# A change to a kernel

A Trainium2 kernel in raw Bass. Each change is traced through the code before it is run; then its result is given, and at the end why.

## The inputs

From the reference program:

~~~python
D_MODEL = 1024
BATCH = 1
SEQ = 256
DEPTH = 2
CHUNK = 64
N_A_LAYERS = max(1, DEPTH // 2)
N_B_LAYERS = DEPTH - N_A_LAYERS
N_HEADS = 16
HEAD_DIM = D_MODEL // N_HEADS
Q_BLOCK = 128
CONV_K = 31
N_EXPERTS = 16
N_GROUPS = 4
EXPERTS_PER_GROUP = N_EXPERTS // N_GROUPS
TOP_K = 2
D_EXPERT = D_MODEL
MOE_BLOCK = 256
ALPHA = (2.0 * DEPTH) ** 0.25
BETA = (8.0 * DEPTH) ** -0.25
LN_EPS = 1e-5
kernel_name = "yoco_conformer_fox_grouped_moe_deepnorm"
_drawn_inputs = setup_inputs
def setup_inputs(seed: int = 0) -> dict:
    key = jax.random.key(seed)
    ks = jax.random.split(key, 32)
    D, H, F, E = D_MODEL, N_HEADS, D_EXPERT, N_EXPERTS
    f32 = jnp.float32
    def nrm(i, shape, scale):
        return jax.random.normal(ks[i], shape, f32) * scale
    w_kvf = jnp.concatenate([
        nrm(20, (D, D), D ** -0.5),
        nrm(21, (D, D), BETA * D ** -0.5),
        nrm(22, (D, H), 0.1 * D ** -0.5)], axis=1)
    return {
        "x": nrm(0, (BATCH, SEQ, D), 1.0),
        "c": nrm(1, (BATCH, D), 1.0),
        "w_ada": nrm(2, (DEPTH, D, 6 * D), 0.1 * D ** -0.5),
        "b_ada": nrm(3, (DEPTH, 6 * D), 0.01),
        "ln_mix_g": 1.0 + nrm(4, (DEPTH, D), 0.02),
        "ln_mix_b": nrm(5, (DEPTH, D), 0.02),
        "ln_ffn_g": 1.0 + nrm(6, (DEPTH, D), 0.02),
        "ln_ffn_b": nrm(7, (DEPTH, D), 0.02),
        "w_pw1": nrm(8, (N_A_LAYERS, D, 2 * D), D ** -0.5),
        "b_pw1": nrm(9, (N_A_LAYERS, 2 * D), 0.01),
        "w_dw": nrm(10, (N_A_LAYERS, CONV_K, 1, D), CONV_K ** -0.5),
        "b_dw": nrm(11, (N_A_LAYERS, D), 0.01),
        "conv_ln_g": 1.0 + nrm(12, (N_A_LAYERS, D), 0.02),
        "conv_ln_b": nrm(13, (N_A_LAYERS, D), 0.02),
        "w_pw2": nrm(14, (N_A_LAYERS, D, D), BETA * D ** -0.5),
        "b_pw2": nrm(15, (N_A_LAYERS, D), 0.01),
        "w_ada_kv": nrm(16, (D, 2 * D), 0.1 * D ** -0.5),
        "b_ada_kv": nrm(17, (2 * D,), 0.01),
        "w_kvf": w_kvf,
        "b_f": 1.0 + 4.0 * jax.random.uniform(ks[23], (H,), f32),
        "w_q": nrm(24, (N_B_LAYERS, D, D), D ** -0.5),
        "w_o": nrm(25, (N_B_LAYERS, D, D), BETA * D ** -0.5),
        "router_w": nrm(26, (D, E), D ** -0.5),
        "router_b": nrm(27, (E,), 0.01),
        "w_gate": nrm(28, (DEPTH, E, D, F), D ** -0.5),
        "w_up": nrm(29, (DEPTH, E, D, F), D ** -0.5),
        "w_down": nrm(30, (DEPTH, E, F, D), BETA * F ** -0.5),
    }
def setup_inputs(seed=0):
    import zlib
    import numpy as np
    out = dict(_drawn_inputs(seed))
    spreads = {}
    factors = {'b_pw1': 3.617, 'conv_ln_g': 3.615, 'b_ada_kv': 4.046}
    for name, (base, spread) in spreads.items():
        noise = np.random.default_rng([zlib.crc32(name.encode()), seed]).standard_normal(out[name].shape)
        drawn = base * np.exp(spread * noise) if base else spread * noise
        out[name] = __import__('jax').numpy.asarray(drawn.astype(out[name].dtype))
    for name, factor in factors.items():
        out[name] = (out[name] * factor).astype(out[name].dtype)
    return out
~~~

## The kernel

This version passes the check below. Parts that the changes do not touch are left out, as marked.

~~~python
import collections
import math
from contextlib import ExitStack
import concourse.bass as bass
from concourse import mybir
F32 = mybir.dt.float32
I32 = mybir.dt.int32
ALU = mybir.AluOpType
ACT = mybir.ActivationFunctionType
AX = mybir.AxisListType
P = 128
BANK = 512
SLOTS = 32
STRIPS = 4
MOST_BLOCKS = 32
RING = 8
MASKED = -1e30
LN_EPS = 1e-5
def trunk_kernel(nc, x, c, w_ada, b_ada, ln_mix_g, ln_mix_b, ln_ffn_g, ln_ffn_b,
                 w_pw1, b_pw1, w_dw, b_dw, conv_ln_g, conv_ln_b, w_pw2, b_pw2,
                 w_ada_kv, b_ada_kv, w_kvf, b_f, w_q, w_o,
                 router_w, router_b, w_gate, w_up, w_down, out):
    DEPTH, E, D, F = w_gate.shape
    SEQ = x.shape[1]
    TAPS = w_dw.shape[1]
    HEADS = b_f.shape[0]
    HD = D // HEADS
    GROUPS, PER = 4, 4
    TT = SEQ // P
    KD = D // P
    KH = KD // 2
    HALF = D // 2
    PAD = TAPS - 1
    ALPHA = (2.0 * DEPTH) ** 0.25
    assert (D, F, TT, HD, E, DEPTH) == (1024, 1024, 2, 64, GROUPS * PER, 2)
    QUART = D // STRIPS
    NC = QUART // P
    assert HALF == BANK and SLOTS * STRIPS == P
    ROW_BA, ROW_BB, ROW_BDW, ROW_LNG, ROW_LNB = range(TAPS, TAPS + 5)
    NROWS = TAPS + 5
    FOURS = (TAPS + 3) // 4
    SHIFTED = SEQ + 4 * (FOURS - 1)
    ADA_G = 4
# ... lines 44 to 48 left out
    L_ADAKV = L_PW2 + 2
# ... lines 50 to 52 left out
    L_WK = L_ADA1_G1 + ADA_G
    L_WV = L_WK + 2
    L_WQ = L_WV + 2
    L_ADA1_G2 = L_WQ + 2
    L_WO = L_ADA1_G2 + ADA_G
    L_MOE1 = L_WO + 2
    LOADS = L_MOE1 + 6 * E
    EXTRA = 1
    home, earlier, visit, opens = [], [], [], {}
# ... lines 62 to 73 left out
        earlier.append(None if i in opens else last_in.get(s))
# ... lines 75 to 77 left out
    def frees(index):
        experts = sum(min(max(index + 1 - first, 0), 6 * E) for first in (L_MOE0, L_MOE1))
        of_expert = any(first <= index < first + 6 * E for first in (L_MOE0, L_MOE1))
        return of_expert, experts if of_expert else index + 1 - experts
    def halves(w):
        return w.rearrange("(h k p) f -> h p k f", h=2, p=P)
    def long_halves(w):
        return w.rearrange("(h p k) f -> h p k f", h=2, p=P)
# ... lines 86 to 98 left out
    ctx = ExitStack()
    with ctx:
        def sb(name, shape, dt=F32):
            return ctx.enter_context(nc.sbuf_tensor(name, shape, dt))
        def sem(name):
            return ctx.enter_context(nc.semaphore(name))
        def slot(index):
            return ring[:, home[index], :] if home[index] < RING else spare
# ... lines 107 to 122 left out
        before = sb("before", [P, P])
# ... lines 124 to 148 left out
        r_s = sb("r_s", [P, TT])
        r_n = sb("r_n", [P, E])
        r_start = sb("r_start", [P, E])
        r_all = sb("r_all", [P, 1])
        place = [sb(f"place{i}", [P, TT]) for i in range(2)]
        share = [sb(f"share{i}", [P, TT]) for i in range(2)]
        blocks_i = sb("blocks_i", [1, E + 1], I32)
        at = [0]
        def part(n, **kw):
            a = work[:, at[0]:at[0] + n]
            at[0] += n
            return a.rearrange(kw["to"], **{k: v for k, v in kw.items() if k != "to"}) if kw else a
        Xg = part(QUART)
        XT = part(QUART, to="p (c s) -> p c s", c=NC)
        hh = part(QUART)
        hhT = part(QUART, to="p (c s) -> p c s", c=NC)
        yb = part(QUART)
        G = part(TT * SLOTS, to="p (t s) -> p t s", t=TT)
        GW = [part(TT * P, to="p (t r s) -> p t r s", t=TT, r=STRIPS) for _ in range(2)]
        GWT = part(SEQ)
        r_over = part(E * SEQ // SLOTS, to="p (e m) -> p e m", e=E)
        r_before = part(E * E, to="p (e f) -> p e f", e=E)
        r_hit = part(TT * E, to="p (t e) -> p t e", t=TT)
        assert at[0] <= 7168 + KD * SEQ - EXTRA * KH * D
        spare = work[:, 7168 + KD * SEQ - KH * D:7168 + KD * SEQ]
        at[0] = 0
        U = part(KD * (SEQ + PAD + 1), to="p (k t) -> p k t", k=KD)
        CV = part(KD * SEQ, to="p (k t) -> p k t", k=KD)
        colrows = part(D)
        brow = part(D)
        SG = part(2 * SEQ, to="p (b t) -> p b t", b=2)
# ... lines 180 to 182 left out
        KT = part(KD * SEQ, to="p (k t) -> p k t", k=KD)
        QT = part(KD * SEQ, to="p (k t) -> p k t", k=KD)
        V = part(TT * D, to="p (t d) -> p t d", t=TT)
        fz = part(SEQ)
        fe = part(SEQ)
        fl = part(SEQ)
        nfc = part(SEQ)
        hflat = hs[:, :, :].rearrange("p t d -> p (t d)")
        PR = hflat[:, 0:1152].rearrange("p (b n) -> p b n", b=3)
        PRT = hflat[:, 1152:1920].rearrange("p (b n) -> p b n", b=2)
        at[0] = 3 * KD * SEQ
        ltok, fq, rmax, nmax, rsum, rinv = (part(TT * HEADS, to="p (t h) -> p t h", t=TT) for _ in range(6))
        PS = ctx.enter_context(nc.psum_tensor("PS", [P, 8, BANK], F32))
        B_GATE, B_UP, B_Y, B_M = 4, 5, 6, 7
        gate_ps, up_ps, X_ps, XT_ps = (PS[:, b, 0:QUART] for b in (4, 5, 6, 7))
        hhT_ps, y_ps, GWT_ps = gate_ps, up_ps, PS[:, 6, 0:SEQ]
        def sums(t, s):
            at = QUART * (STRIPS * t + s) if STRIPS == 2 else BANK * s + QUART * t
            return PS[:, at // BANK, at % BANK:at % BANK + QUART]
        landed = [sem(f"landed{i}") for i in range(RING + EXTRA)]
        half_free = sem("half_free")
# ... lines 204 to 264 left out
        sil_ready = sem("sil_ready")
        hh_ready = sem("hh_ready")
        hh_turned = sem("hh_turned")
        hhT_copied = sem("hhT_copied")
        GW_turned = sem("GW_turned")
        GWT_copied = sem("GWT_copied")
        down_half = sem("down_half")
        down_done = sem("down_done")
        none_pending = sem("none_pending")
        G_begun = sem("G_begun")
        GW_begun = sem("GW_begun")
        moved_on = sem("moved_on")
        counted = sem("counted")
        weighed = sem("weighed")
        sums_done = sem("sums_done")
        yb_copied = sem("yb_copied")
# ... lines 281 to 303 left out
        CONV_PE = (5, 6, 7)
        DVE_STEPS = (("u", 0), ("conv", (0,), 0, 11), ("u", 1), ("conv", (0, 1), (11, 0), 9), ("u", 2),
# ... lines 306 to 310 left out
        SHIFTS = 7
        def shifted(n):
            tile = hT[:, :, :].rearrange("p k t -> p (k t)")
            return tile[:, (n % SHIFTS) * SHIFTED:(n % SHIFTS + 1) * SHIFTED]
        def stacks(i):
            tile = hs[:, :, :].rearrange("p t d -> p (t d)")
            return tile[:, (i % 2) * D:(i % 2 + 1) * D].rearrange("p (g m c) -> p g m c", g=4, c=32)
        CONSTS = 26
        COLROWS = 16 * 5
        LATER = 16 * 9
        ROUTER = 16 * 6
        ROWS = 16 * 4
        SPREADS0 = 10
        COUNTED, WEIGHED = 6, 5
        block = ctx.enter_context(nc.Block())
        @block.sync
        def _(sp):
            def load(index, source):
                if index in opens:
                    sp.wait_ge(logits_done, opens[index] + 1)
                elif earlier[index] is not None:
                    of_expert, count = frees(earlier[index])
                    sp.wait_ge(expert_free if of_expert else half_free, count)
                where = slot(index)
                if len(source.shape) == 3:
                    where = where.rearrange("p (k f) -> p k f", k=source.shape[1])
                else:
                    where = where.rearrange("p (q c f) -> p q c f", q=source.shape[1], c=NC)
                sp.dma_start(where, source).then_inc(landed[home[index]], 16)
            def load_wide(index, w):
                for j in range(ADA_G):
                    load(index + j, w[j])
            def load_pair(index, w):
                for h in range(2):
                    load(index + h, w[h])
            def load_experts(index, l):
                for e in range(E):
                    for m, w in enumerate((gate_h, up_h, down_h)):
                        for h in range(2):
                            load(index + 6 * e + 2 * m + h, w[l * E + e, h])
            sp.dma_start(cact[:, :], c.rearrange("o (p k) -> (o p) k", p=P)).then_inc(c_in, 16)
            load_wide(L_ADA0_G0, wide_ada[0][0])
            load_wide(L_PW1, wide_pw1)
            load_wide(L_ADA0_G1, wide_ada[0][1])
            load_wide(L_ADA0_G2, wide_ada[0][2])
            load_pair(L_PW2, pw2_h)
            load_wide(L_ADAKV, wide_kv)
            load_wide(L_ADA1_G0, wide_ada[1][0])
            load_experts(L_MOE0, 0)
            load_wide(L_ADA1_G1, wide_ada[1][1])
            load_pair(L_WK, wk_h)
            load_pair(L_WV, wv_h)
            load_pair(L_WQ, wq_h)
            load_wide(L_ADA1_G2, wide_ada[1][2])
            load_pair(L_WO, wo_h)
            load_experts(L_MOE1, 1)
        @block.gpsimd
        def _(pool):
# ... lines 369 to 379 left out
            slots_i = hflat[:, 0:SLOTS].bitcast(I32)
            pool.iota(slots_i, [[1, SLOTS]], base=1, channel_multiplier=0).then_inc(consts, 1)
            limits_i = hflat[:, SLOTS:SLOTS + SEQ // SLOTS].bitcast(I32)
            pool.iota(limits_i, [[SLOTS, SEQ // SLOTS]], base=0, channel_multiplier=0).then_inc(consts, 1)
            pool.memset(ahead[:, :, :], float(SLOTS)).then_inc(consts, 1)
            for v in range(PER):
                last = pool.memset(later[:, :, v:v + 1], float(PER - 1 - v))
# ... lines 387 to 427 left out
            def pass_tiles_on(l):
                pool.wait_ge(routed, l + 1)
                for e in range(E):
                    blocks = pool.value_load(blocks_i[0:1, e:e + 1], min_val=1, max_val=SEQ // SLOTS)
                    pool.reg_add(n_pool, n_pool, blocks)
                    n = pool.snap(n_pool)
                    for used in (gate_half, gate_done, up_half, up_done, down_half, down_done):
                        pool.wait_ge(used, n)
                        pool.sem_inc(expert_free, 1)
# ... lines 437 to 444 left out
        def _(act):
            def load_bias(tile, w, n, signal):
                for q in range(4):
                    src = w.rearrange("(g q n) -> q g n", g=n, q=4)[q:q + 1]
                    act.dma_start(tile[32 * q:32 * q + 1, :, :], src).then_inc(signal, 16)
# ... lines 450 to 464 left out
            def copy_hT():
                for b in (0, 2):
                    act.wait_ge(h_turned, 4 * turned[0] + b + 1)
                    act.activation(hT[:, 2 * b:2 * b + 2, :], PS[:, b, :].rearrange("p (k t) -> p k t", k=2),
                                   ACT.Copy).then_inc(hT_copied, 1)
                turned[0] += 1
            norms = [0]
            def layer_norm_root():
# ... lines 473 to 477 left out
                for t in range(TT):
# ... lines 479 to 483 left out
                    else:
                        y, dst = PS[:, 2 * t:2 * t + 2, :].rearrange("p b n -> p (b n)"), hs[:, t, :]
                    act.activation(dst, y, ACT.Copy).then_inc(y_read, 1)
                for t in range(TT):
                    act.wait_ge(ln_var, norms[0] + 1)
                    act.activation(rstd[:, t:t + 1], mv[:, t, 1:2], ACT.Sqrt, bias=eps[:, 0:1]).then_inc(ln_sd, 1)
                    norms[0] += 1
            def moe(l):
                act.wait_ge(lmax_ready, l + 1)
                act.activation(r_ex[:, :, :], r_ex[:, :, :], ACT.Exp).then_inc(lexp_ready, 1)
                def take_x(n):
                    act.wait_ge(X_summed, n + l)
                    act.activation(Xg, X_ps, ACT.Copy).then_inc(X_copied, 1)
                def block_of(n):
                    act.wait_ge(gate_done, n)
                    act.activation(hh, gate_ps, ACT.Silu).then_inc(sil_ready, 1)
                    take_x(n + 1)
                    act.wait_ge(hh_turned, n)
                    act.activation(hhT.rearrange("p c s -> p (c s)"), hhT_ps, ACT.Copy).then_inc(hhT_copied, 1)
                    act.wait_ge(down_done, n)
                    act.activation(yb, y_ps, ACT.Copy).then_inc(yb_copied, 1)
                act.wait_ge(routed, l + 1)
                take_x(act.snap(n_act) + 1)
                blocks = act.value_load(blocks_i[0:1, E:E + 1], min_val=E, max_val=MOST_BLOCKS)
                with act.Fori(0, blocks):
                    block_of(act.snap(n_act) + 1)
                    act.reg_add(n_act, n_act, 1)
            n_act = ctx.enter_context(act.register("blocks_act"))
            act.reg_mov(n_act, 0)
            copy_hT()
            for f in range(KD):
                act.wait_ge(u_mm, f + 1)
                if f >= 2:
# ... lines 517 to 519 left out
            def take_shifted(n):
                act.wait_ge(u_shifted, n + 1)
                if n >= SHIFTS:
                    act.wait_ge(shift_used, n - SHIFTS + 1)
                act.activation(shifted(n), PS[:, 1 + n % 3, 0:SHIFTED], ACT.Copy).then_inc(shift_copied, 1)
            def take_conv(i):
                f = CONV_PE[i]
                act.wait_ge(shift_used, 4 * (i + 1))
                act.activation(CV[:, f, :], PS[:, f, 0:SEQ], ACT.Identity,
                               bias=colv[:, f, ROW_BDW:ROW_BDW + 1]).then_inc(conv_ready, 1)
# ... lines 530 to 549 left out
            for b in range(4):
                act.wait_ge(k_done, 1)
                act.activation(KT[:, 2 * b:2 * b + 2, :], PS[:, b, :].rearrange("p (k t) -> p k t", k=2),
                               ACT.Copy).then_inc(k_copied, 1)
            act.wait_ge(fz_ready, 1)
            act.activation(fe[0:HEADS, :], fe[0:HEADS, :], ACT.Exp, scale=-1.0).then_inc(fe_ready, 1)
# ... lines 556 to 558 left out
            for b in range(4):
                act.wait_ge(q_done, 1)
                act.activation(QT[:, 2 * b:2 * b + 2, :], PS[:, 4 + b, :].rearrange("p (k t) -> p k t", k=2),
                               ACT.Copy, scale=float(HD) ** -0.5).then_inc(q_copied, 1)
            def probs(h):
                act.wait_ge(nmax_ready, h + 1)
                act.activation(PR[:, h % 3, 0:P], PS[:, 4 + h % 2, 0:P], ACT.Exp, bias=nmax[:, 0, h:h + 1],
                               accum_out=rsum[:, 0, h:h + 1])
                act.activation(PR[:, h % 3, P:3 * P], PS[:, 4 + h % 2, P:3 * P], ACT.Exp,
                               bias=nmax[:, 1, h:h + 1], accum_out=rsum[:, 1, h:h + 1]).then_inc(exp_done, 1)
            def take_o(h):
                act.wait_ge(o_done, h + 1)
                r = HD * (h % 2)
                act.activation(hT[r:r + HD, h // 2, :], PS[r:r + HD, h % 2, 0:SEQ], ACT.Copy).then_inc(o_copied, 1)
            for i in range(HEADS + 3):
                if i < HEADS:
# ... lines 575 to 586 left out
        def _(pe):
            def quarter(index, k, n):
                return slot(index).rearrange("p (k f) -> p k f", k=n)[:, k, :]
            def arrived(index):
                pe.wait_ge(landed[home[index]], 16 * visit[index])
            owed = [0]
            def behind(ins):
                if owed[0]:
                    ins.then_inc(half_free, owed[0])
                    owed[0] = 0
            def ada_load(index, j, bank):
                arrived(index + j)
                for kk in range(2):
                    k = 2 * j + kk
                    for q in range(4):
                        last = pe.matmul(PS[32 * q:32 * q + 32, bank, :], crep[:, k, :],
                                         quarter(index + j, kk, 2)[:, q * BANK:(q + 1) * BANK],
                                         start=(k == 0), stop=(k == KD - 1), tile_position=(0, 32 * q))
                        if kk == q == 0:
                            behind(last)
                if j < ADA_G - 1:
                    last.then_inc(half_free, 1)
                else:
                    last.then_inc(ada_done, 1)
                    owed[0] = 1
            def ada(index, bank):
                for j in range(ADA_G):
                    ada_load(index, j, bank)
            spreads = [0]
            def spread_row(row, col=None):
                n = spreads[0]
                if n >= 2:
                    pe.wait_ge(spread_used, n - 1)
                for i in range(2):
                    r, v = row(i)
                    last = pe.matmul(PS[:, 4 + 2 * (n % 2) + i, :], ones[r:r + 1, :], v, start=True, stop=True)
                    if i == 0:
                        behind(last)
                last.then_inc(spread, 1)
                spreads[0] += 1
            def spread_mod(tile, v):
                def row(i):
                    q = 2 * (v % 2) + i
                    return 32 * q, tile[32 * q:32 * q + 1, v // 2, :]
                spread_row(row)
            def spread_ln(r):
                spread_row(lambda i: (32 * r, lnrows[32 * r:32 * r + 1, i * BANK:(i + 1) * BANK]))
            hs_turned = [0]
            def turn_h():
                n = hs_turned[0]
                pe.wait_ge(h_ready, 2 * n + 2)
                for b in range(4):
                    for k in (2 * b, 2 * b + 1):
                        for t in range(TT):
                            last = pe.transpose(PS[:, b, (k % 2) * SEQ + t * P:(k % 2) * SEQ + (t + 1) * P],
                                                hs[:, t, k * P:(k + 1) * P], ident[:, :])
                    last.then_inc(h_turned, 1)
                hs_turned[0] += 1
                pe.wait_ge(hT_copied, 4 * (n + 1))
            def project(index, banks, done=None, chunk_ready=None):
                for h in range(2):
                    arrived(index + h)
# ... lines 649 to 664 left out
            def project_T(index, banks, done):
# ... lines 666 to 679 left out
                owed[0] = 1
            def norm_spreads(l, which, ada_index=None):
                spread_mod(modv[l], (2, 5)[which])
                if ada_index is not None:
                    pe.wait_ge(y_read, TT * (2 * l + which + 1))
                    ada(ada_index, 0)
                pe.wait_ge(rows_in[l], ROWS)
                spread_ln(2 * which)
                spread_ln(2 * which + 1)
            def moe(index, l):
# ... lines 690 to 694 left out
                def zero_sums():
                    for b in range(4):
                        behind(pe.matmul(PS[:, b, :], ident[0:1, 1:2].to_broadcast([1, P]), hs[0:1, 0, 0:BANK],
                                         start=True, stop=False, skip_group_check=True))
# ... lines 699 to 715 left out
                def sum_x(n):
                    pe.wait_ge(G_built, n + l)
                    for t in range(TT):
                        for q in range(STRIPS):
                            last = pe.matmul(X_ps[SLOTS * q:SLOTS * (q + 1), :], G[:, t, :],
                                             hs[:, t, q * QUART:(q + 1) * QUART], start=(t == 0),
                                             stop=(t == TT - 1), tile_position=(0, SLOTS * q),
                                             skip_group_check=True)
                    last.then_inc(X_summed, 1)
                def turn_x(n):
                    pe.wait_ge(X_copied, n + l)
                    for cc in range(NC):
                        last = pe.transpose(XT_ps[:, cc * P:(cc + 1) * P], Xg[:, cc * P:(cc + 1) * P], ident[:, :])
                    last.then_inc(X_turned, 1)
                def strips(load, h, rows, dst, signal):
                    arrived(load + h)
                    for kk in range(KH):
                        q, cc = divmod(KH * h + kk, NC)
                        for s in range(STRIPS):
                            last = pe.matmul(dst[SLOTS * s:SLOTS * (s + 1), :], rows[:, cc, SLOTS * q:SLOTS * (q + 1)],
                                             quarter(load + h, kk, KH)[:, QUART * s:QUART * (s + 1)],
                                             start=(h == 0 and kk == 0), stop=(h == 1 and kk == KH - 1),
                                             tile_position=(0, SLOTS * s), skip_group_check=True)
                    last.then_inc(signal, 1)
                def turn_hh(n):
                    pe.wait_ge(hh_ready, n)
                    columns = hh.rearrange("s (p c) -> s c p", c=NC)
                    for cc in range(NC):
                        last = pe.transpose(hhT_ps[:, cc * P:(cc + 1) * P], columns[:, cc, :], ident[:, :])
                    last.then_inc(hh_turned, 1)
                def turn_gw(n):
                    pe.wait_ge(GW_built, n)
                    for t in range(TT):
                        last = pe.transpose(GWT_ps[:, t * P:(t + 1) * P],
                                            GW[0][:, t, :, :].rearrange("p r s -> p (r s)"), ident[:, :])
                    last.then_inc(GW_turned, 1)
                def combine(n, closes=False):
                    pe.wait_ge(yb_copied, n)
                    pe.wait_ge(GWT_copied, n)
                    for t in range(TT):
                        for s in range(STRIPS):
                            last = pe.matmul(sums(t, s),
                                      GWT[SLOTS * s:SLOTS * (s + 1), t * P:(t + 1) * P],
                                      yb[SLOTS * s:SLOTS * (s + 1), :], start=False,
                                      stop=(closes and t == TT - 1), tile_position=(SLOTS * s, 0),
                                      skip_group_check=True)
                            if closes and t == TT - 1:
                                last.then_inc(sums_done, 1)
                def block_of(n, load):
                    pe.wait_ge(XT_copied, n + l)
                    strips(load, 0, XT, gate_ps, gate_half)
                    combine(n)
                    strips(load, 1, XT, gate_ps, gate_done)
                    strips(load + 2, 0, XT, up_ps, up_half)
                    strips(load + 2, 1, XT, up_ps, up_done)
                    sum_x(n + 1)
                    turn_hh(n)
                    turn_x(n + 1)
                    turn_gw(n)
                    pe.wait_ge(hhT_copied, n)
                    strips(load + 4, 0, hhT, y_ps, down_half)
                    strips(load + 4, 1, hhT, y_ps, down_done)
                pe.wait_ge(routed, l + 1)
                sum_x(pe.snap(n_pe) + 1)
                turn_x(pe.snap(n_pe) + 1)
                for e in range(E):
                    blocks = pe.value_load(blocks_i[0:1, e:e + 1], min_val=1, max_val=SEQ // SLOTS)
                    with pe.Fori(0, blocks):
                        block_of(pe.snap(n_pe) + 1, index + 6 * e)
                        pe.reg_add(n_pe, n_pe, 1)
                combine(pe.snap(n_pe) + 1, closes=True)
            n_pe = ctx.enter_context(pe.register("blocks_pe"))
            pe.reg_mov(n_pe, 0)
            pe.wait_ge(consts, CONSTS)
            pe.wait_ge(c_spread, 1)
            ada_load(L_ADA0_G0, 0, 0)
            ada_load(L_ADA0_G0, 1, 0)
# ... lines 793 to 828 left out
            def shift_u(i):
                f = CONV_PE[i]
                pe.wait_ge(u_ready, f + 1)
                for q in range(4):
                    n = 4 * i + q
                    if n >= 3:
                        pe.wait_ge(shift_copied, n - 2)
                    for s in range(4):
                        last = pe.matmul(PS[32 * s:32 * s + 32, 1 + n % 3, 0:SHIFTED], ident[:, 32 * q:32 * q + 32],
                                         U[:, f, s:s + SHIFTED], start=True, stop=True, tile_position=(0, 32 * s),
                                         skip_group_check=True)
                    last.then_inc(u_shifted, 1)
            def conv_fours(i):
                f = CONV_PE[i]
                pe.wait_ge(stack_ready, i + 1)
                pe.wait_ge(shift_copied, 4 * i + 4)
                for m in range(FOURS):
                    for q in range(4):
                        last = pe.matmul(PS[32 * q:32 * q + 32, f, 0:SEQ], stacks(i)[:, q, m, :],
                                         shifted(4 * i + q)[:, 4 * m:4 * m + SEQ], start=(m == 0), stop=(m == FOURS - 1),
                                         tile_position=(0, 32 * q), skip_group_check=True)
                        if m == FOURS - 1:
                            last.then_inc(shift_used, 1)
# ... lines 852 to 935 left out
            def turn_probs(h):
                pe.wait_ge(p_ready, h + 1)
                for i in range(3):
                    last = pe.transpose(PS[:, 2 + h % 2, i * P:(i + 1) * P], PR[:, h % 3, i * P:(i + 1) * P], ident[:, :])
                last.then_inc(p_turned, 1)
            def weigh(h):
                pe.wait_ge(pT_copied, h + 1)
                if h >= 2:
                    pe.wait_ge(o_copied, h - 1)
                r = HD * (h % 2)
                o = PS[r:r + HD, h % 2, :]
                v = V[:, :, h * HD:(h + 1) * HD]
                pe.matmul(o[:, 0:P], v[:, 0, :], PRT[:, h % 2, 0:P], start=True, stop=True)
                pe.matmul(o[:, P:2 * P], v[:, 0, :], PRT[:, h % 2, P:2 * P], start=True, stop=False)
                pe.matmul(o[:, P:2 * P], v[:, 1, :], PRT[:, h % 2, 2 * P:3 * P], start=False,
                          stop=True).then_inc(o_done, 1)
# ... lines 952 to 970 left out
        def _(dve):
            chain = [0]
            def link(ins):
                chain[0] += 1
                ins.then_inc(dchain, 1)
                dve.wait_ge(dchain, chain[0])
            turned, adas, spreads, norms, ys = [0], [0], [0], [0], [0]
            def copy_hT():
                for b in (1, 3):
                    dve.wait_ge(h_turned, 4 * turned[0] + b + 1)
                    dve.tensor_copy(hT[:, 2 * b:2 * b + 2, :],
                                    PS[:, b, :].rearrange("p (k t) -> p k t", k=2)).then_inc(hT_copied, 1)
                turned[0] += 1
            def add_ada(tile, g, bank):
                adas[0] += 1
                dve.wait_ge(ada_done, adas[0])
                dve.scalar_tensor_tensor(out=tile[:, g, :], in0=tile[:, g, :], scalar=plus1[:, g:g + 1],
                                         in1=PS[:, bank, :], op0=ALU.add, op1=ALU.add).then_inc(ada_added, 1)
            def spread_banks():
                n = spreads[0]
                dve.wait_ge(spread, n + 1)
                spreads[0] += 1
                b = 4 + 2 * (n % 2)
                return PS[:, b:b + 2, :].rearrange("p b n -> p (b n)")
            def with_row(dst, src, op, done=None):
                row = spread_banks()
                for t in range(TT):
                    last = dve.tensor_tensor(dst[:, t, :], src[:, t, :], row, op)
                    if done is not None:
                        last.then_inc(done, 1)
                if done is not None:
                    return
                last.then_inc(spread_used, 1)
                dve.wait_ge(spread_used, spreads[0])
            def modulate():
                def by_chunk(a):
                    return a.rearrange("s (h p k) -> s h k p", h=2, k=KH)
                def chunks(t):
                    return hs[:, t, :].rearrange("s (h k p) -> s h k p", h=2, k=KH)
# ... lines 1010 to 1015 left out
                for t in range(TT):
                    dve.tensor_tensor(chunks(t), chunks(t), by_chunk(row), ALU.add).then_inc(h_ready, 1)
                hn[0] += 2
                dve.wait_ge(h_ready, hn[0])
                dve.sem_inc(spread_used, 1)
            hn = [0]
            def close_sublayer(ada_next=None, done=None):
                ys[0] += 1
                row = spread_banks()
# ... lines 1025 to 1050 left out
            def ranks(rank, compared, values, n):
                for d in range(1, n):
                    link(dve.tensor_tensor(compared[:, :, 0:n - d], values[:, :, 0:n - d], values[:, :, d:n], ALU.is_ge))
                    link(dve.tensor_tensor(rank[:, :, d:n], rank[:, :, d:n], compared[:, :, 0:n - d], ALU.add))
                    link(dve.tensor_tensor(rank[:, :, 0:n - d], rank[:, :, 0:n - d], compared[:, :, 0:n - d], ALU.subtract))
            def moe(l):
# ... lines 1057 to 1060 left out
                dve.tensor_tensor(r_ex[:, :, :], r_p[:, :, :], r_s[:, :].unsqueeze(2).to_broadcast([P, TT, E]),
                                  ALU.subtract).then_inc(lmax_ready, 1)
                dve.wait_ge(lexp_ready, l + 1)
                link(dve.tensor_reduce(r_s[:, :], r_ex[:, :, :], AX.X, ALU.add))
# ... lines 1065 to 1087 left out
                if l == 0:
                    dve.sem_inc(yb_copied, 1)
                    dve.sem_inc(GWT_copied, 1)
                dve.wait_ge(pos_done, l + 1)
                dve.wait_ge(sel_ready, l + 1)
                link(dve.tensor_tensor(r_over[:, :, :], PS[:, B_M, 0:E].unsqueeze(2).to_broadcast([P, E, SEQ // SLOTS]),
                                       limits[:, :].unsqueeze(1).to_broadcast([P, E, SEQ // SLOTS]), ALU.is_gt))
                link(dve.tensor_reduce(r_n[:, :], r_over[:, :, :], AX.X, ALU.add))
                dve.tensor_copy(blocks_i[:, 0:E], r_n[0:1, :]).then_inc(counted, 1)
                dve.tensor_reduce(r_all[:, :], r_n[:, :], AX.X, ALU.add).then_inc(counted, 1)
                link(dve.tensor_tensor(r_before[:, :, :], ahead[:, :, :],
                                       r_n[:, :].unsqueeze(1).to_broadcast([P, E, E]), ALU.mult))
                link(dve.tensor_reduce(r_start[:, :], r_before[:, :, :], AX.X, ALU.add))
                link(dve.scalar_tensor_tensor(out=r_pos[:, :, :],
                                              in0=PS[:, B_UP, 0:TT * E].rearrange("p (t e) -> p t e", t=TT), scalar=1.0,
                                              in1=r_start[:, :].unsqueeze(1).to_broadcast([P, TT, E]),
                                              op0=ALU.add, op1=ALU.add))
                link(dve.tensor_tensor(r_pos[:, :, :], r_pos[:, :, :], r_sel[:, :, :], ALU.mult))
                dve.tensor_reduce(place[0][:, :], r_pos[:, :, :], AX.X, ALU.max).then_inc(counted, 1)
                dve.tensor_reduce(place[1][:, :], r_pos[:, :, :], AX.X, ALU.add).then_inc(counted, 1)
                dve.wait_ge(counted, COUNTED * l + 4)
                dve.tensor_copy(blocks_i[:, E:E + 1], r_all[0:1, :]).then_inc(counted, 1)
                dve.tensor_tensor(place[1][:, :], place[1][:, :], place[0][:, :], ALU.subtract).then_inc(counted, 1)
                dve.wait_ge(counted, COUNTED * (l + 1))
                dve.sem_inc(routed, 1)
                def build_G(n):
                    for t in range(TT):
                        last = dve.tensor_scalar(G[:, t, :], slots[:, :], place[0][:, t:t + 1], None, ALU.is_equal)
                    last.then_inc(G_begun, 1)
                    dve.wait_ge(G_begun, n + l)
                    for t in range(TT):
                        last = dve.scalar_tensor_tensor(out=G[:, t, :], in0=slots[:, :], scalar=place[1][:, t:t + 1],
                                                        in1=G[:, t, :], op0=ALU.is_equal, op1=ALU.add)
                    last.then_inc(G_built, 1)
                def build_GW(n):
                    every = slots[:, :].unsqueeze(1).to_broadcast([P, STRIPS, SLOTS])
                    for i in range(2):
                        for t in range(TT):
                            last = dve.tensor_scalar(GW[i][:, t, :, :], every, place[i][:, t:t + 1], share[i][:, t:t + 1],
                                                     ALU.is_equal, ALU.mult)
                    last.then_inc(GW_begun, 1)
                    dve.wait_ge(GW_begun, n)
                    dve.tensor_tensor(GW[0], GW[0], GW[1], ALU.add).then_inc(GW_built, 1)
                def take_xT(n):
                    dve.wait_ge(X_turned, n + l)
                    dve.tensor_copy(XT.rearrange("p c s -> p (c s)"), XT_ps).then_inc(XT_copied, 1)
                def block_of(n):
                    build_GW(n)
                    for i in range(2):
                        last = dve.tensor_scalar(place[i][:, :], place[i][:, :], float(SLOTS), None, ALU.subtract)
                    last.then_inc(moved_on, 1)
                    dve.wait_ge(moved_on, n)
                    build_G(n + 1)
                    dve.wait_ge(up_done, n)
                    dve.wait_ge(sil_ready, n)
                    dve.tensor_tensor(hh, hh, up_ps, ALU.mult).then_inc(hh_ready, 1)
                    take_xT(n + 1)
                    dve.wait_ge(GW_turned, n)
                    dve.tensor_copy(GWT, GWT_ps).then_inc(GWT_copied, 1)
                build_G(dve.snap(n_dve) + 1)
                if l == 0:
                    add_ada(modv[1], 0, B_Y)
                dve.tensor_tensor(r_hit[:, :, :], r_pos[:, :, :],
                                  place[0][:, :].unsqueeze(2).to_broadcast([P, TT, E]), ALU.is_equal).then_inc(weighed, 1)
                dve.wait_ge(weighed, WEIGHED * l + 1)
                dve.tensor_tensor(r_hit[:, :, :], r_hit[:, :, :], r_wn[:, :, :], ALU.mult).then_inc(weighed, 1)
                dve.wait_ge(weighed, WEIGHED * l + 2)
                dve.tensor_reduce(share[0][:, :], r_hit[:, :, :], AX.X, ALU.add).then_inc(weighed, 1)
                dve.tensor_tensor(r_wn[:, :, :], r_wn[:, :, :], r_hit[:, :, :], ALU.subtract).then_inc(weighed, 1)
                dve.wait_ge(weighed, WEIGHED * l + 4)
                dve.tensor_reduce(share[1][:, :], r_wn[:, :, :], AX.X, ALU.add).then_inc(weighed, 1)
                dve.wait_ge(weighed, WEIGHED * (l + 1))
                take_xT(dve.snap(n_dve) + 1)
                blocks = dve.value_load(blocks_i[0:1, E:E + 1], min_val=E, max_val=MOST_BLOCKS)
                with dve.Fori(0, blocks):
                    block_of(dve.snap(n_dve) + 1)
                    dve.reg_add(n_dve, n_dve, 1)
            n_dve = ctx.enter_context(dve.register("blocks_dve"))
            dve.reg_mov(n_dve, 0)
            dve.memset(U[:, :, 0:PAD], 0.0)
            link(dve.memset(U[:, :, PAD + SEQ:PAD + SEQ + 1], 0.0))
            dve.wait_ge(consts, CONSTS)
            dve.wait_ge(c_acted, 1)
# ... lines 1171 to 1185 left out
            for step, f, *taps in DVE_STEPS:
                if step == "u":
                    dve.wait_ge(sig_ready, f + 1)
                    dve.scalar_tensor_tensor(out=U[:, f, PAD:PAD + SEQ], in0=PS[:, f, 0:SEQ],
                                             scalar=colv[:, f, ROW_BA:ROW_BA + 1], in1=SG[:, f % 2, :],
                                             op0=ALU.add, op1=ALU.mult).then_inc(u_ready, 1)
                    continue
                first, count = taps
# ... lines 1194 to 1217 left out
            for k in range(KD):
                dve.tensor_tensor(CV[:, k, :], CV[:, k, :], PS[:, 4, 0:SEQ], ALU.subtract).then_inc(cen_ready, 1)
            dve.wait_ge(cen_ready, KD)
            dve.wait_ge(csd_ready, 1)
# ... lines 1222 to 1242 left out
            dve.scalar_tensor_tensor(out=fl[0:HEADS, :], in0=fz[0:HEADS, :], scalar=0.0, in1=fe[0:HEADS, :],
                                     op0=ALU.min, op1=ALU.subtract).then_inc(logf_ready, 1)
            copy_hT()
            dve.wait_ge(logf_turned, 1)
# ... lines 1247 to 1251 left out
            def row_max(h):
                b = 4 + h % 2
                dve.wait_ge(s_done, h + 1)
                dve.tensor_reduce(rmax[:, 0, h:h + 1], PS[:, b, 0:P], AX.X, ALU.max)
                link(dve.tensor_reduce(rmax[:, 1, h:h + 1], PS[:, b, P:3 * P], AX.X, ALU.max))
                link(dve.tensor_tensor(rmax[:, :, h], rmax[:, :, h], fq[:, :, h], ALU.add))
                dve.tensor_tensor(nmax[:, :, h], fq[:, :, h], rmax[:, :, h], ALU.subtract).then_inc(nmax_ready, 1)
            def normalise(h):
                dve.wait_ge(exp_done, h + 1)
                link(dve.reciprocal(rinv[:, :, h], rsum[:, :, h]))
                dve.tensor_scalar(PR[:, h % 3, 0:P], PR[:, h % 3, 0:P], rinv[:, 0, h:h + 1], None, ALU.mult)
                dve.tensor_scalar(PR[:, h % 3, P:3 * P], PR[:, h % 3, P:3 * P], rinv[:, 1, h:h + 1], None,
                                  ALU.mult).then_inc(p_ready, 1)
            def copy_pT(h):
                dve.wait_ge(p_turned, h + 1)
                dve.tensor_copy(PRT[:, h % 2, :], PS[:, 2 + h % 2, 0:3 * P]).then_inc(pT_copied, 1)
# ... lines 1268 to 1280 left out
_INS = ["x", "c", "w_ada", "b_ada", "ln_mix_g", "ln_mix_b", "ln_ffn_g", "ln_ffn_b",
# ... lines 1282 to 1284 left out
def kernel(**inputs):
# ... lines 1286 to 1291 left out
    for name in _INS:
        a = _np.ascontiguousarray(inputs[name])
        arrays[f"in_{name}_dram"] = a
        args.append(nc.dram_tensor(f"in_{name}_dram", a.shape, _mybir.dt.from_np(a.dtype), kind="ExternalInput").ap())
    shape = arrays["in_x_dram"].shape
    args.append(nc.dram_tensor("out_0_dram", shape, _mybir.dt.float32, kind="ExternalOutput").ap())
# ... lines 1298 to 1301 left out
~~~

## The check

Each version is built for the chip and then run in the instruction-level simulator with its race detector on. The run must end, and the outputs must be finite and agree with the reference within bounds. A version can fail by a data race, a semaphore race, a deadlock, NaN or inf, wrong values, a read of memory that it has not written, or a refusal by the build. The simulator fills memory that was never written with NaN and refuses most reads of bytes that still belong to an earlier tile.

## Change 1, to the kernel above

~~~diff
--- before.py
+++ after.py
@@ -12,7 +12,6 @@
 BANK = 512
 SLOTS = 32
 STRIPS = 4
-MOST_BLOCKS = 32
 RING = 8
 MASKED = -1e30
 LN_EPS = 1e-5
@@ -149,10 +148,10 @@
         r_s = sb("r_s", [P, TT])
         r_n = sb("r_n", [P, E])
         r_start = sb("r_start", [P, E])
-        r_all = sb("r_all", [P, 1])
         place = [sb(f"place{i}", [P, TT]) for i in range(2)]
+        late = [sb(f"late{i}", [P, TT]) for i in range(2)]
         share = [sb(f"share{i}", [P, TT]) for i in range(2)]
-        blocks_i = sb("blocks_i", [1, E + 1], I32)
+        blocks_i = sb("blocks_i", [1, E], I32)
         at = [0]
         def part(n, **kw):
             a = work[:, at[0]:at[0] + n]
@@ -161,6 +160,8 @@
         Xg = part(QUART)
         XT = part(QUART, to="p (c s) -> p c s", c=NC)
         hh = part(QUART)
+        MOST = SEQ // SLOTS
+        hhT_all = part(MOST * QUART)
         hhT = part(QUART, to="p (c s) -> p c s", c=NC)
         yb = part(QUART)
         G = part(TT * SLOTS, to="p (t s) -> p t s", t=TT)
@@ -195,7 +196,7 @@
         PS = ctx.enter_context(nc.psum_tensor("PS", [P, 8, BANK], F32))
         B_GATE, B_UP, B_Y, B_M = 4, 5, 6, 7
         gate_ps, up_ps, X_ps, XT_ps = (PS[:, b, 0:QUART] for b in (4, 5, 6, 7))
-        hhT_ps, y_ps, GWT_ps = gate_ps, up_ps, PS[:, 6, 0:SEQ]
+        hhT_ps, y_ps, GWT_ps = (PS[:, b, QUART:2 * QUART] for b in (4, 7, 6))
         def sums(t, s):
             at = QUART * (STRIPS * t + s) if STRIPS == 2 else BANK * s + QUART * t
             return PS[:, at // BANK, at % BANK:at % BANK + QUART]
@@ -265,6 +266,7 @@
         sil_ready = sem("sil_ready")
         hh_ready = sem("hh_ready")
         hh_turned = sem("hh_turned")
+        hhT_kept = sem("hhT_kept")
         hhT_copied = sem("hhT_copied")
         GW_turned = sem("GW_turned")
         GWT_copied = sem("GWT_copied")
@@ -274,6 +276,8 @@
         G_begun = sem("G_begun")
         GW_begun = sem("GW_begun")
         moved_on = sem("moved_on")
+        late_on = sem("late_on")
+        combined = sem("combined")
         counted = sem("counted")
         weighed = sem("weighed")
         sums_done = sem("sums_done")
@@ -321,7 +325,7 @@
         ROUTER = 16 * 6
         ROWS = 16 * 4
         SPREADS0 = 10
-        COUNTED, WEIGHED = 6, 5
+        COUNTED, WEIGHED = 4, 7
         block = ctx.enter_context(nc.Block())
         @block.sync
         def _(sp):
@@ -494,22 +498,32 @@
                 def take_x(n):
                     act.wait_ge(X_summed, n + l)
                     act.activation(Xg, X_ps, ACT.Copy).then_inc(X_copied, 1)
-                def block_of(n):
+                def hidden_of(n, j):
                     act.wait_ge(gate_done, n)
                     act.activation(hh, gate_ps, ACT.Silu).then_inc(sil_ready, 1)
                     take_x(n + 1)
                     act.wait_ge(hh_turned, n)
-                    act.activation(hhT.rearrange("p c s -> p (c s)"), hhT_ps, ACT.Copy).then_inc(hhT_copied, 1)
+                    act.activation(hhT_all[:, bass.ds(j * QUART, QUART)], hhT_ps, ACT.Copy).then_inc(hhT_kept, 1)
+                def result_of(n, j):
+                    act.wait_ge(hhT_kept, n + 1)
+                    act.activation(hhT.rearrange("p c s -> p (c s)"), hhT_all[:, bass.ds(j * QUART, QUART)],
+                                   ACT.Copy).then_inc(hhT_copied, 1)
                     act.wait_ge(down_done, n)
                     act.activation(yb, y_ps, ACT.Copy).then_inc(yb_copied, 1)
                 act.wait_ge(routed, l + 1)
                 take_x(act.snap(n_act) + 1)
-                blocks = act.value_load(blocks_i[0:1, E:E + 1], min_val=E, max_val=MOST_BLOCKS)
-                with act.Fori(0, blocks):
-                    block_of(act.snap(n_act) + 1)
-                    act.reg_add(n_act, n_act, 1)
+                for e in range(E):
+                    blocks = act.value_load(blocks_i[0:1, e:e + 1], min_val=1, max_val=MOST)
+                    with act.Fori(0, blocks) as j:
+                        hidden_of(act.snap(n_act) + 1, j)
+                        act.reg_add(n_act, n_act, 1)
+                    with act.Fori(0, blocks) as j:
+                        result_of(act.snap(m_act) + 1, j)
+                        act.reg_add(m_act, m_act, 1)
             n_act = ctx.enter_context(act.register("blocks_act"))
             act.reg_mov(n_act, 0)
+            m_act = ctx.enter_context(act.register("results_act"))
+            act.reg_mov(m_act, 0)
             copy_hT()
             for f in range(KD):
                 act.wait_ge(u_mm, f + 1)
@@ -761,17 +775,21 @@
                                       skip_group_check=True)
                             if closes and t == TT - 1:
                                 last.then_inc(sums_done, 1)
-                def block_of(n, load):
+                    if not closes:
+                        last.then_inc(combined, 1)
+                def hidden_of(n, load):
                     pe.wait_ge(XT_copied, n + l)
+                    pe.wait_ge(hhT_kept, n)
                     strips(load, 0, XT, gate_ps, gate_half)
-                    combine(n)
                     strips(load, 1, XT, gate_ps, gate_done)
                     strips(load + 2, 0, XT, up_ps, up_half)
                     strips(load + 2, 1, XT, up_ps, up_done)
                     sum_x(n + 1)
                     turn_hh(n)
                     turn_x(n + 1)
+                def result_of(n, load):
                     turn_gw(n)
+                    combine(n)
                     pe.wait_ge(hhT_copied, n)
                     strips(load + 4, 0, hhT, y_ps, down_half)
                     strips(load + 4, 1, hhT, y_ps, down_done)
@@ -779,13 +797,18 @@
                 sum_x(pe.snap(n_pe) + 1)
                 turn_x(pe.snap(n_pe) + 1)
                 for e in range(E):
-                    blocks = pe.value_load(blocks_i[0:1, e:e + 1], min_val=1, max_val=SEQ // SLOTS)
+                    blocks = pe.value_load(blocks_i[0:1, e:e + 1], min_val=1, max_val=MOST)
                     with pe.Fori(0, blocks):
-                        block_of(pe.snap(n_pe) + 1, index + 6 * e)
+                        hidden_of(pe.snap(n_pe) + 1, index + 6 * e)
                         pe.reg_add(n_pe, n_pe, 1)
-                combine(pe.snap(n_pe) + 1, closes=True)
+                    with pe.Fori(0, blocks):
+                        result_of(pe.snap(m_pe) + 1, index + 6 * e)
+                        pe.reg_add(m_pe, m_pe, 1)
+                combine(pe.snap(m_pe) + 1, closes=True)
             n_pe = ctx.enter_context(pe.register("blocks_pe"))
             pe.reg_mov(n_pe, 0)
+            m_pe = ctx.enter_context(pe.register("results_pe"))
+            pe.reg_mov(m_pe, 0)
             pe.wait_ge(consts, CONSTS)
             pe.wait_ge(c_spread, 1)
             ada_load(L_ADA0_G0, 0, 0)
@@ -1088,13 +1111,13 @@
                 if l == 0:
                     dve.sem_inc(yb_copied, 1)
                     dve.sem_inc(GWT_copied, 1)
+                    dve.sem_inc(hhT_kept, 1)
                 dve.wait_ge(pos_done, l + 1)
                 dve.wait_ge(sel_ready, l + 1)
                 link(dve.tensor_tensor(r_over[:, :, :], PS[:, B_M, 0:E].unsqueeze(2).to_broadcast([P, E, SEQ // SLOTS]),
                                        limits[:, :].unsqueeze(1).to_broadcast([P, E, SEQ // SLOTS]), ALU.is_gt))
                 link(dve.tensor_reduce(r_n[:, :], r_over[:, :, :], AX.X, ALU.add))
-                dve.tensor_copy(blocks_i[:, 0:E], r_n[0:1, :]).then_inc(counted, 1)
-                dve.tensor_reduce(r_all[:, :], r_n[:, :], AX.X, ALU.add).then_inc(counted, 1)
+                dve.tensor_copy(blocks_i[:, :], r_n[0:1, :]).then_inc(counted, 1)
                 link(dve.tensor_tensor(r_before[:, :, :], ahead[:, :, :],
                                        r_n[:, :].unsqueeze(1).to_broadcast([P, E, E]), ALU.mult))
                 link(dve.tensor_reduce(r_start[:, :], r_before[:, :, :], AX.X, ALU.add))
@@ -1105,8 +1128,7 @@
                 link(dve.tensor_tensor(r_pos[:, :, :], r_pos[:, :, :], r_sel[:, :, :], ALU.mult))
                 dve.tensor_reduce(place[0][:, :], r_pos[:, :, :], AX.X, ALU.max).then_inc(counted, 1)
                 dve.tensor_reduce(place[1][:, :], r_pos[:, :, :], AX.X, ALU.add).then_inc(counted, 1)
-                dve.wait_ge(counted, COUNTED * l + 4)
-                dve.tensor_copy(blocks_i[:, E:E + 1], r_all[0:1, :]).then_inc(counted, 1)
+                dve.wait_ge(counted, COUNTED * l + 3)
                 dve.tensor_tensor(place[1][:, :], place[1][:, :], place[0][:, :], ALU.subtract).then_inc(counted, 1)
                 dve.wait_ge(counted, COUNTED * (l + 1))
                 dve.sem_inc(routed, 1)
@@ -1123,7 +1145,7 @@
                     every = slots[:, :].unsqueeze(1).to_broadcast([P, STRIPS, SLOTS])
                     for i in range(2):
                         for t in range(TT):
-                            last = dve.tensor_scalar(GW[i][:, t, :, :], every, place[i][:, t:t + 1], share[i][:, t:t + 1],
+                            last = dve.tensor_scalar(GW[i][:, t, :, :], every, late[i][:, t:t + 1], share[i][:, t:t + 1],
                                                      ALU.is_equal, ALU.mult)
                     last.then_inc(GW_begun, 1)
                     dve.wait_ge(GW_begun, n)
@@ -1131,8 +1153,7 @@
                 def take_xT(n):
                     dve.wait_ge(X_turned, n + l)
                     dve.tensor_copy(XT.rearrange("p c s -> p (c s)"), XT_ps).then_inc(XT_copied, 1)
-                def block_of(n):
-                    build_GW(n)
+                def hidden_of(n):
                     for i in range(2):
                         last = dve.tensor_scalar(place[i][:, :], place[i][:, :], float(SLOTS), None, ALU.subtract)
                     last.then_inc(moved_on, 1)
@@ -1142,7 +1163,14 @@
                     dve.wait_ge(sil_ready, n)
                     dve.tensor_tensor(hh, hh, up_ps, ALU.mult).then_inc(hh_ready, 1)
                     take_xT(n + 1)
+                def result_of(n):
+                    build_GW(n)
+                    for i in range(2):
+                        last = dve.tensor_scalar(late[i][:, :], late[i][:, :], float(SLOTS), None, ALU.subtract)
+                    last.then_inc(late_on, 1)
+                    dve.wait_ge(late_on, n)
                     dve.wait_ge(GW_turned, n)
+                    dve.wait_ge(combined, n)
                     dve.tensor_copy(GWT, GWT_ps).then_inc(GWT_copied, 1)
                 build_G(dve.snap(n_dve) + 1)
                 if l == 0:
@@ -1156,14 +1184,22 @@
                 dve.tensor_tensor(r_wn[:, :, :], r_wn[:, :, :], r_hit[:, :, :], ALU.subtract).then_inc(weighed, 1)
                 dve.wait_ge(weighed, WEIGHED * l + 4)
                 dve.tensor_reduce(share[1][:, :], r_wn[:, :, :], AX.X, ALU.add).then_inc(weighed, 1)
+                for i in range(2):
+                    dve.tensor_copy(late[i][:, :], place[i][:, :]).then_inc(weighed, 1)
                 dve.wait_ge(weighed, WEIGHED * (l + 1))
                 take_xT(dve.snap(n_dve) + 1)
-                blocks = dve.value_load(blocks_i[0:1, E:E + 1], min_val=E, max_val=MOST_BLOCKS)
-                with dve.Fori(0, blocks):
-                    block_of(dve.snap(n_dve) + 1)
-                    dve.reg_add(n_dve, n_dve, 1)
+                for e in range(E):
+                    blocks = dve.value_load(blocks_i[0:1, e:e + 1], min_val=1, max_val=MOST)
+                    with dve.Fori(0, blocks):
+                        hidden_of(dve.snap(n_dve) + 1)
+                        dve.reg_add(n_dve, n_dve, 1)
+                    with dve.Fori(0, blocks):
+                        result_of(dve.snap(m_dve) + 1)
+                        dve.reg_add(m_dve, m_dve, 1)
             n_dve = ctx.enter_context(dve.register("blocks_dve"))
             dve.reg_mov(n_dve, 0)
+            m_dve = ctx.enter_context(dve.register("results_dve"))
+            dve.reg_mov(m_dve, 0)
             dve.memset(U[:, :, 0:PAD], 0.0)
             link(dve.memset(U[:, :, PAD + SEQ:PAD + SEQ + 1], 0.0))
             dve.wait_ge(consts, CONSTS)
~~~

### Trace

1. Hunks in order.
- Constants and buffers: `MOST_BLOCKS` and `r_all` go; `late[0..1]` arrive; `blocks_i` becomes `[1, E]`.
- `work`: `MOST = 8` and `hhT_all`, 2048 words, inserted after `hh`; every later part moves up.
- PSUM: `hhT_ps` becomes bank 4 cols 256:512, `y_ps` bank 7 cols 256:512, `GWT_ps` bank 6 cols 256:512.
- Semaphores: `hhT_kept`, `late_on`, `combined`. `COUNTED` 4, `WEIGHED` 7.
- ACT, PE, DVE: each block loop splits into a `hidden_of` loop and a `result_of` loop per expert, with second counters `m_act`, `m_pe`, `m_dve`.
- DVE: a preset on `hhT_kept`, copies into `late`, `build_GW` reads `late`.

2. Does the work area still fit? Xg, XT, hh end at 768; `hhT_all` at 2816; hhT 3072; yb 3328; G 3392; GW 3904; GWT 4160; r_over 4288; r_before 4544; r_hit 4576. The assert allows 7168 + 2048 − 4096 = 5120, where `spare` starts. It holds with 544 words to spare. The moved parts now overlie CV (2296..4344) and the start of `colrows` in layer 0, and QT and part of V in layer 1. The visible writes to them follow the router, when convolution and attention have been consumed. Whoever gives yb and GWT their first contents sits in left-out lines of `moe`; they are addressed by name, so they move too.

3. Counters on DVE. `counted`: blocks copy 1, place[0] 2, place[1] 3, then `wait_ge(counted, COUNTED * l + 3)`, subtract makes 4, and the wait for 4(l+1) is met. `weighed`: is_equal 1, mult 2, share[0] 3, r_wn 4, share[1] 5, two `late` copies 7. The waits at 7l+1, +2, +4 and 7(l+1) agree. `late` is copied after the initial `build_G`, before any `place` subtraction, so both start at the same positions.

4. First block, layer 0. DVE does `sem_inc(hhT_kept, 1)` before `routed`, so PE's `wait_ge(hhT_kept, n)` with n=1 passes. PE fills gate and up, `sum_x(2)` waits `G_built` 2, which DVE gives after `moved_on` 1. ACT does Silu, `take_x(2)` on `X_summed` 2, then waits `hh_turned` 1. DVE multiplies hh on `up_done` 1 and `sil_ready` 1. PE transposes into bank 4; ACT copies to `hhT_all[:, 0:256]`, making `hhT_kept` 2. For an expert of three blocks, the middle trip n=2 waits `hhT_kept` 2 before gate strips touch bank 4 again. The last trip stores at 512:768. No circular wait: `take_x(n+1)` needs `sum_x(n+1)`, which PE issues before `turn_hh`.

5. Result loop, m=1. DVE builds GW from `late`, subtracts 32, waits `late_on` 1, then `GW_turned` 1 and `combined` 1. PE: `turn_gw(1)`, `combine(1)` on presets yb_copied 1 and GWT_copied 1, then `combined` becomes 1, then waits `hhT_copied` 1. ACT waits `hhT_kept` 2 (preset plus one), copies `hhT_all` at j=0, raises `hhT_copied`. PE makes y; ACT copies yb. So `combine` precedes the overwriting of GWT by its own `combined` count, and precedes the overwriting of yb because `down_done` m follows it on PE. For m=2, `combine(2)` waits yb_copied 2 and GWT_copied 2, block 1's pair. After N blocks the closing combine waits N+1 on both, which preset plus N supplies.

6. Can layer 1's first combine add a stale pair? It is n=N0+1, already satisfied; the replaced code made the same call at this count, before any new yb. Whether yb and GWT are zero then depends on lines left out of `moe`. The change leaves those lines as they are, and nothing new writes yb or GWT between `routed` and that combine: DVE's GWT copy waits `combined`, ACT's yb copy waits `down_done`. Not judged further.

7. PSUM banks now shared across phases. The Trainium skill's PSUM page says two engines on one bank and quadrant collide whatever the columns, so each bank needs ordering, not just disjoint halves.
- Bank 4: Silu read, then `turn_hh` through `hh_ready`; the hhT copy, then gate through `hhT_kept`.
- Bank 6: ACT's X read ends before `turn_gw`, because `turn_x(n+1)` waited `X_copied`. DVE's GWT read after an expert's last result precedes the next expert's `build_G`; `sum_x` waits that `G_built`. The PSUM page's strict FIFO for VectorE orders the earlier copy.
- Bank 7: DVE's last `take_xT` precedes `build_GW` on DVE, and PE waits `GW_built` before writing y. ACT's last y read precedes its next `take_x`, whose `X_copied` gates `turn_x`. Within the result loop `yb_copied` gates the next y.
- Bank 5 now holds only up; `hh_ready` orders its reader before the next up.

8. Accumulation bits. The PSUM page says a starting matmul clears a whole bank on its quadrants. Is a group open when a neighbour half starts? Gate closes before `turn_hh`, X closes before `turn_gw`, y has no XT transpose between its first and last matmul because PE runs the loops apart. Sums in banks 0–3 receive no start during the blocks.

9. SBUF reuse. `hhT` is rewritten by ACT at m+1 after `wait_ge(down_done, m)`. `hhT_all` slot 0 of the next expert is written by ACT, which had read it itself earlier and whose y wait came after. GW is rewritten only after `GW_turned`. G(n+1) follows `take_xT(n)`, whose `X_turned` followed `sum_x(n)`. Each read of `hhT_all` index j was written in the same expert's hidden loop with the same j, under 8.

10. Weights. POOL waits all six `used` semaphores for n before freeing each. Every gate and up trip of an expert finishes before its down trips, the counts still reach n, and slots stay until then. All six loads fit in nine slots, and the hidden loop frees nothing needed later.

11. Legality. `bass.ds(j * QUART, QUART)` gives ACT a register-held free offset into SBUF, element aligned, with j bounded by `max_val=MOST`. The Trainium skill does not say how the builder bounds the loop variable. ACT and DVE load each block count after `routed`, as PE does. Three extra semaphores and a few bytes are small growth.

12. Weighing: no fault stands. The riskiest new access is PE's writing of bank 7 or 6 in the next expert's hidden loop while ACT reads y or DVE reads GWT; `wait_ge(X_copied, n + l)` and `wait_ge(G_built, n + l)` close it. Residual doubt lies in the left-out initialisation and the dynamic slice. The forecast is a pass.

Verdict before the run: it passes the check (chance of passing: 85 in 100).

### Result

The version passed the check. It also gave the right result on a Trainium2 chip.

## Why change 1 passed

A near version failed with a data race:

~~~text
PsumBankConflict: PSUM bank conflict (core 0): PE WRITE(PS) and the earlier Activation READ(PS) both use PSUM bank 5, partitions 0-31, and nothing orders them: the earlier instruction is Activation instruction #80 and engine PE is only synchronized with Activation instructions through #79.
Prior Instruction I-1557 : ACT Activation wait:S[down_done]>=R[Activation_tmp_1544] out=[dt.float32@work_set+3072:[[9216, 128], [1, 256]]] in=[dt.float32@PS_set+2816:[[4096, 128], [1, 256]], 0, 1, 0] func=ActivationFunctionType.Copy  update:S[yb_copied]++1
[cut]
~~~

From that version to this one:

~~~diff
--- before.py
+++ after.py
@@ -197,5 +197,5 @@
         B_GATE, B_UP, B_Y, B_M = 4, 5, 6, 7
         gate_ps, up_ps, X_ps, XT_ps = (PS[:, b, 0:QUART] for b in (4, 5, 6, 7))
-        hhT_ps, y_ps, GWT_ps = (PS[:, b, QUART:2 * QUART] for b in (4, 5, 6))
+        hhT_ps, y_ps, GWT_ps = (PS[:, b, QUART:2 * QUART] for b in (4, 7, 6))
         def sums(t, s):
             at = QUART * (STRIPS * t + s) if STRIPS == 2 else BANK * s + QUART * t
@@ -506,5 +506,5 @@
                     act.activation(hhT_all[:, bass.ds(j * QUART, QUART)], hhT_ps, ACT.Copy).then_inc(hhT_kept, 1)
                 def result_of(n, j):
-                    act.wait_ge(hhT_kept, n)
+                    act.wait_ge(hhT_kept, n + 1)
                     act.activation(hhT.rearrange("p c s -> p (c s)"), hhT_all[:, bass.ds(j * QUART, QUART)],
                                    ACT.Copy).then_inc(hhT_copied, 1)
@@ -780,4 +780,5 @@
                 def hidden_of(n, load):
                     pe.wait_ge(XT_copied, n + l)
+                    pe.wait_ge(hhT_kept, n)
                     strips(load, 0, XT, gate_ps, gate_half)
                     strips(load, 1, XT, gate_ps, gate_done)
@@ -1111,4 +1112,5 @@
                     dve.sem_inc(yb_copied, 1)
                     dve.sem_inc(GWT_copied, 1)
+                    dve.sem_inc(hhT_kept, 1)
                 dve.wait_ge(pos_done, l + 1)
                 dve.wait_ge(sel_ready, l + 1)
~~~

The place that could most easily break is the end of an expert's result loop. ACT's `act.activation(yb, y_ps, ACT.Copy)` may still be reading while PE starts the next expert's `hidden_of`.

The near version put `y_ps` in bank 5, which also holds `up_ps`. Its message names the ACT copy into yb (wait on `down_done`, update of `yb_copied`) and a PE write of bank 5, partitions 0-31. The PE instruction's own line is cut; it is likely the first up strip. At that point PE has met `XT_copied` from the previous hidden loop, and it waits on `yb_copied` only in the later `combine`. So PE is ordered only through #79, and the read is #80.

With `y_ps` in bank 7, PE's next write there is `turn_x(n+1)`, after `pe.wait_ge(X_copied, n + l)`. ACT issues that `take_x` after the y copy in its in-order queue. Within the result loop, `pe.wait_ge(yb_copied, n)` precedes the next y strips. In the other direction, DVE's `take_xT` precedes `build_GW`, and PE awaits `GW_built` before y. The `hhT_kept` lines of the diff put ACT's hhT copy out of bank 4 before the next gate strips; they do not order the y read.

The deciding rule, from the message and the PSUM page, is that two engines on one bank and quadrant need an order even at disjoint columns. The kernel before the change also shared bank 5, but there `combine(n)` stood between the first gate strips and the up strips, so its `pe.wait_ge(yb_copied, n)` put the previous block's y copy before the next up write; that version passes the check.

The trace in hindsight. Step 7 decided it: it treated each bank as the unit to order and closed bank 7 with "whose `X_copied` gates `turn_x`", which is the order the near version's bank 5 lacked. The first sentence of step 10 holds only one semaphore at a time: the printed loop waits for one count and frees one load, and does not wait for all six first. The recounted totals stand: parts end at 4576, the limit is 5120, 544 words are spare, and the message's yb offset 3072 agrees. Step 6 (first contents of yb and GWT) and step 10 ("All six loads fit in nine slots") rested on left-out lines. The pass settles the doubts over the initialisation and the dynamic slice for this input.

To carry over. When one block loop is split into two and a PSUM result moves to another bank, find the next PE write to that bank across the loop boundary, and check that it waits, directly or through another engine's wait, on the increment of that read itself, or of a compute instruction or a drain the reading engine issues after it.
